# A change to a kernel

A Trainium2 kernel in raw Bass. Each change is traced through the code before it is run; then its result is given, and at the end why.

## The inputs

From the reference program:

~~~python
D_MODEL = 1024
BATCH = 1
SEQ = 128
DEPTH = 1
DEC_BATCH = 1
DEC_SEQ = 1024
PAST_LEN = 128
GRID_W = 64
H_A = 8
DK_A = 128
DV_A = 128
D_QK = H_A * DK_A
D_VA = H_A * DV_A
CHUNK = 64
CONV_K = 4
CONV_PAD_L = 2
D_B = 1024
NB_B = 8
BW_B = D_B // NB_B
LRU_C = 8.0
EPS = 1e-6
OFF_QKV = 2 * D_QK + D_VA
OFF_ZA = OFF_QKV + D_VA
OFF_XB = OFF_ZA + D_B
OFF_ZB = OFF_XB + D_B
IN_COLS = OFF_ZB + 4 * H_A
kernel_name = 'hybrid_gdn_rglru_prefix_diffusion_step'
~~~

The reference program's inputs, by name, type and shape:

~~~text
x_prompt: float32 [1, 128, 1024]
x_sample: float32 [1, 1024, 1024]
state_a_fwd: float32 [1, 1, 8, 128, 128]
state_a_bwd: float32 [1, 1, 8, 128, 128]
state_b_fwd: float32 [1, 1, 1024]
state_b_bwd: float32 [1, 1, 1024]
c: float32 [1, 1024]
c_ctx: float32 [1024]
norm_w: float32 [1, 1024]
w_mod: float32 [1, 1024, 3072]
b_mod: float32 [1, 3072]
w_in: float32 [1, 1024, 6176]
conv_a_w: float32 [1, 4, 3072]
conv_a_b: float32 [1, 3072]
a_log_fwd: float32 [1, 8]
dt_bias_fwd: float32 [1, 8]
a_log_bwd: float32 [1, 8]
dt_bias_bwd: float32 [1, 8]
onorm_a_w: float32 [1, 128]
conv_b_w: float32 [1, 4, 1024]
conv_b_b: float32 [1, 1024]
lru_wa_fwd: float32 [1, 8, 128, 128]
lru_ba_fwd: float32 [1, 1024]
lru_wx_fwd: float32 [1, 8, 128, 128]
lru_bx_fwd: float32 [1, 1024]
lru_lambda_fwd: float32 [1, 1024]
lru_wa_bwd: float32 [1, 8, 128, 128]
lru_ba_bwd: float32 [1, 1024]
lru_wx_bwd: float32 [1, 8, 128, 128]
lru_bx_bwd: float32 [1, 1024]
lru_lambda_bwd: float32 [1, 1024]
w_proj_a: float32 [1, 1024, 1024]
w_proj_b: float32 [1, 1024, 1024]
w_gate: float32 [1, 1024, 2048]
b_gate: float32 [1, 2048]
w_out: float32 [1, 1024, 1024]
final_norm_w: float32 [1024]
~~~

## The kernel

This version passes the check below. Parts that the changes do not touch are left out, as marked.

~~~python
from contextlib import ExitStack
import concourse.bass as bass
import numpy as np
from concourse import mybir
F32 = mybir.dt.float32
F32R = mybir.dt.float32r
ALU = mybir.AluOpType
ACT = mybir.ActivationFunctionType
AX = mybir.AxisListType
P = 128
D = 1024
KT = D // P
H = 8
CTX, LAT = 128, 1024
TOK = CTX + LAT
NT = TOK // P
TG = 3
NG = NT // TG
GW = TG * P
DIRS = 2
# ... lines 21 to 25 left out
GAP = TAPS - 1
RAW = PAD_L + CTX + GAP + LAT + 1
CONV = RAW - GAP
# ... lines 29 to 35 left out
PB_GATE = PB + 88
# ... lines 37 to 50 left out
class Resident:
    def __init__(self, nc, ctx):
        sb = lambda name, shape, dt=F32: ctx.enter_context(nc.sbuf_tensor(name, shape, dt))
        self.ident = sb("ident", [P, P + 1])
        self.par = sb("par", [P, 3 * P])
        with nc.sbuf_tensor("xt", [P, KT, TOK], F32) as self.xt:
            pass
        self.hhi = sb("h_hi", [P, KT, TOK], F32R)
        with nc.sbuf_tensor("x_rows", [P, NT, D], F32) as self.xin:
            pass
        self.hlo = sb("h_lo", [P, KT, TOK], F32R)
# ... lines 62 to 66 left out
class Shared:
# ... lines 68 to 73 stand in the diff
            pass
        self.dt = sb("d_dt", [P, NI, P])
        flat = self.dt[:, :, :].rearrange("p t c -> p (t c)")
        self.xc = flat[:, 0:CONV]
        self.gw = flat[:, CONV + 1:CONV + 1 + 4 * P].rearrange("p (k n) -> p k n", k=4)
        self.sems = {n: nc.alloc_semaphore("s_" + n) for n in ("w_in0", "w_in1", "gw_in", "oa_store", "st_store")}
# ... lines 80 to 85 left out
def split_product(pe, out, hi, lo, rhi, rlo, k, last, stop=True):
    pe.matmul(out, hi, rhi, start=(k == 0), stop=False)
    pe.matmul(out, hi, rlo, start=False, stop=False)
    return pe.matmul(out, lo, rhi, start=False, stop=(last and stop))
# ... lines 90 to 92 left out
def evacuate_lru(act, rows, src, q):
    g = q % NG
    if q >= NG:
        return act.activation(rows[:, 1, g * GW:(g + 1) * GW], src[:, 0:GW], ACT.Copy)
    if g == 0:
        act.activation(rows[:, 0, PAD_L:PAD_L + CTX], src[:, 0:CTX], ACT.Copy)
    t0 = max(g * GW, CTX)
    r0, r1 = (t0 - CTX) // GRID_W, ((g + 1) * GW - CTX) // GRID_W
    lat = rows[:, 0, PAD_L + LAT0:PAD_L + LAT0 + LAT].rearrange("p (w r) -> p r w", r=GRID_R)
    return act.activation(lat[:, r0:r1, :], src[:, t0 - g * GW:GW].rearrange("p (r w) -> p r w", w=GRID_W), ACT.Copy)
def gate_weights_in(sp, A, W, i):
    for k, name in enumerate(("lru_wa_fwd", "lru_wx_fwd", "lru_wa_bwd", "lru_wx_bwd")):
        sp.dma_start(W.gw[:, k, :], A[name][0, i]).then_inc(W.sems["gw_in"], 16)
def front_stage(nc, R, A, oa, rows, decay_rows, gate_rows, W):
    with ExitStack() as ctx:
        sb = lambda name, shape, dt=F32: ctx.enter_context(nc.sbuf_tensor(name, shape, dt))
        sems = []
        def sem(name):
            sems.append(nc.alloc_semaphore(name))
            return sems[-1]
        B = 32
        Q = P // B
        BB = B * B
        wst, whi, wlo, dt = W.wst[:, 0], W.whi, W.wlo, W.dt
        R.gates = sb("gates", [P, 5, DIRS, H, NT])
        k2 = sb("d_k", [P, 2, CONV])
        q2 = sb("d_q", [P, CONV])
        v2 = sb("d_v", [P, CONV])
        row2 = sb("d_row2", [P, RAW])
        cb_ = sb("d_cb", [P, CONV])
# ... lines 123 to 128 left out
        with nc.sbuf_tensor("wg_hl", [P, KT, 8 * H], F32R) as wghl:
# ... lines 130 to 145 left out
        gu, gw, gl, gr, gt = (qgf[:, 1472 + 144 * i:1616 + 144 * i] for i in range(5))
        temp = W.wst[:, 1].rearrange("p k n -> p (k n)")
        wmod = (flat_of(w1)[:, 0:D], flat_of(w1)[:, D:2 * D], flat_of(w2)[:, 0:D], flat_of(w2)[:, D:2 * D],
# ... lines 149 to 156 stand in the diff
        sct = sb("silu_c_tanh", [P, 2 * KT])
# ... lines 158 to 179 left out
        bank = [ctx.enter_context(nc.psum_tensor(f"db{i}", [P, 512], F32)) for i in range(8)]
        kacc = kq[:, 0:NT, :]
# ... lines 182 to 187 left out
        NF = NG + 1
# ... lines 189 to 192 left out
        S = {n: sem("d_" + n) for n in (
            "w_in", "w_hi", "w_lo",  "proj_mm", "proj_out", "clear", "taps", "tap0", "silu", "sq_q", "ssq_mm", "ssq",
            "kt", "ssk", "kn", "ssk4", "nc", "root", "kk", "u", "bf", "bb", "bin", "uz", "x_set", "t1", "t2",
            "w1d", "w1p", "w2c", "w2p", "w_lod", "tz", "vt_mm", "vt", "kq_mm", "kqt", "mt", "mt_out", "it", "it_out", "eg_in0", "eg_in1",
            "qg", "gr_in", "dsel", "dexp", "st_in", "p1", "vnu", "p2", "vk", "vn", "p3", "st", "st0", "ov",
            "consts_in", "rows_in", "small_in", "rows_zero", "c_in", "c_t", "c_done", "sil_c_t", "silu_c", "ident_in", "wm0", "wm1",
# ... lines 199 to 225 left out
        order = lambda h, s: 3 * h + ((0, 2, 1)[s] if h == 0 else s)
# ... lines 227 to 232 stand in the diff
        for h_ in range(H):
            column_of += ([c * D + (h_ + 1) * P for c in QKV] if h_ < H - 1 else [4 * D, 5 * D]) + [3 * D + h_ * P]
        column_of.append(4 * D + P)
# ... lines 236 to 264 left out
        def gl_rows(n):
            return slice(n * B, n * B + 2)
        def mt_bank(n):
            return bank[(0, 1, 3)[n % NG]]
        def front_sync(sp):
            def load(j):
                if j:
                    low_done(sp, j - 1)
                sp.dma_start(wst[:, :, :], w_in[:, :, column_of[j]:column_of[j] + P]).then_inc(S["w_in"], 16)
# ... lines 274 to 332 left out
            load(2)
            load(3)
            sp.wait_ge(S["dec_copy"], 1)
# ... lines 336 to 370 stand in the diff
                    load(block_of(h, 3))
                sp.wait_ge(S["t2"], h + 1)
                sp.wait_ge(S["t1"], h + 1)
                for d in (1, 0):
                    if d == 0:
                        sp.wait_ge(S["w2c"], (h + 1) * 4)
                        sp.wait_ge(S["w2p"], (h + 1) * 4)
                    src = decay_rows[GR_EXPCUM * DIRS + d, h * NT + 1:(h + 1) * NT, :].rearrange("t p -> (t p)")
                    sp.dma_start(qg[:, d, 1:NT, :].rearrange("p t c -> p (t c)"),
                                 src.unsqueeze(0).broadcast_to([P, LAT])).then_inc(S[f"eg_in{d}"], 16)
                if not last:
                    sp.wait_ge(S["kqt"], (h + 1) * NG * DIRS)
                    decay_in(h + 1)
# ... lines 384 to 390 stand in the diff
                    sp.dma_start(W.wst[:, 1], A["w_gate"][0].rearrange("(k p) n -> p k n", p=P)[:, :, 0:P]
                                 ).then_inc(W.sems["w_in0"], 16)
# ... lines 393 to 400 stand in the diff
                    sp.dma_start(A[name][0, 0, h], state0[:, d, :]).then_inc(S["st_store"], 16)
# ... lines 402 to 409 stand in the diff
            pool.wait_ge(S["clear"], 2)
            for t in range(NT):
                pool.wait_ge(S["x_sq"], t + 1)
                pool.tensor_scalar(ms[:, t:t + 1], ss[:, t:t + 1], 1.0 / D, EPS, ALU.mult, ALU.add).then_inc(S["x_ms"], 1)
                pool.wait_ge(S["x_ms"], t + 1)
                pool.tensor_tensor(rstd[:, t:t + 1], ms[:, t:t + 1], half[:, 0, t:t + 1], ALU.pow
                                   ).then_inc(S["x_rstd"], 1)
# ... lines 417 to 452 left out
            for h in range(H):
# ... lines 454 to 463 left out
                pool.wait_ge(S["bf"], (h + 1) * Q)
                pool.wait_ge(S["bb"], (h + 1) * Q)
                low_done(pool, block_of(h, 1))
                pool.wait_ge(S["ro"], h)
                for b in range(Q):
# ... lines 469 to 474 stand in the diff
                    pool.tensor_copy(dst[bs, ns, bs], src_[bs, :].rearrange("p (b n) -> p n b", n=B)[:, ns, :]
                                     ).then_inc(S[sem], 1)
                fwd, bwd = slice(0, NT), slice(NT, NI)
# ... lines 478 to 487 left out
                if not last:
                    select_decays(h + 1)
                    pool.wait_ge(S["w1d"], (h + 1) * 2)
# ... lines 491 to 496 stand in the diff
        def front_scalar(act):
            def high(j):
                act.wait_ge(S["w_in"], 16 * j + 16)
                if j >= 2:
                    act.wait_ge(S["proj_mm"], (j - 1) * NG)
                act.activation(whi[:, j % 2], wst[:, :, :], ACT.Copy).then_inc(S["w_hi"], 1)
# ... lines 503 to 508 left out
            def evac_lru(j, g, q):
                gi = j * NG + g
                act.wait_ge(S["proj_mm"], gi + 1)
                evacuate_lru(act, rows, bank[6 + gi % 2], q).then_inc(S["proj_out"], 1)
# ... lines 513 to 532 left out
            def z_out(h, g):
                if g == 0:
                    if h < H - 1:
                        act.wait_ge(S["taps"], 3 * h + 4)
                    else:
                        act.wait_ge(S["fin"], h * NF)
                evac(block_of(h, 3), g, row_of(h, 3))
# ... lines 540 to 674 left out
            for h in range(H):
# ... lines 676 to 729 left out
                if not last:
                    first_tap(h + 1, 1)
# ... lines 732 to 737 stand in the diff
                    act.activation(w2[bs, ns, bs], amat[bs, :].rearrange("p (b n) -> p n b", n=B)[:, ns, :], ACT.Copy
                                   ).then_inc(S["w2c"], 1)
                first_block(0, slice(0, NT))
                first_block(1, slice(0, NT))
                act.wait_ge(S["t1"], h + 1)
                act.activation(w1[2 * B:3 * B, NT:NI, 2 * B:3 * B],
# ... lines 744 to 749 stand in the diff
                                   ).then_inc(S["mt_out"], 1)
                first_block(1, slice(NT, NI))
                next_query(h, 2)
                def back_out(level):
                    width = level * B
                    for p, (t0, t1) in reversed(tuple(enumerate(back_parts(level)))):
                        for d in range(DIRS if level < 3 else 1):
                            row0, at = back_row(level, d), back_at(level, d, p)
# ... lines 758 to 760 left out
                            act.activation((w1, w2)[d][row0:row0 + B, d * NT + t0:d * NT + t1, col:col + width],
                                           back_bank(level, d, p)[at:at + B, 0:(t1 - t0) * width].rearrange(
# ... lines 763 to 769 stand in the diff
                        t = step_tile(s, d)
                        if s < STEPS - 1:
                            act.wait_ge(S["vk"], (h * (STEPS - 1) + s) * DIRS + d + 1)
                        else:
                            act.wait_ge(S["p2"], (h * STEPS + s) * DIRS + d + 1)
# ... lines 775 to 778 left out
                    if s == 0:
                        for d in range(DIRS):
                            act.wait_ge(S["p3"], h * (STEPS - 1) * DIRS + d + 1)
                            if h:
                                act.wait_ge(S["st_store"], h * 16 * DIRS)
# ... lines 784 to 791 stand in the diff
                        elif s == 1:
                            silu(h + 1, 0)
                        elif s == 7:
                            silu_value(h + 1, 0)
                        elif s == 8:
# ... lines 797 to 811 stand in the diff
            ones = R.ident[:, P:P + 1]
            def project(j, g, ks=range(KT)):
                gi = j * NG + g
                if ks[0] == 0:
                    if g == 0:
                        low_done(pe, j)
                    if gi > 2 * NG:
                        pe.wait_ge(S["proj_out"], gi - 1)
                ts = slice(g * GW, (g + 1) * GW)
                for k in ks:
                    mm = split_product(pe, proj_bank(gi)[:, 0:GW], whi[:, j % 2, k, :], wlo[:, j % 2, k, :],
                                       R.hhi[:, k, ts], R.hlo[:, k, ts], k, k == KT - 1)
                if ks[-1] == KT - 1:
                    mm.then_inc(S["proj_mm"], 1)
            def turned(out, src, g):
                for t in range(TG * g, TG * (g + 1)):
# ... lines 828 to 835 stand in the diff
            pe.transpose(bank[4][:, 0:2 * KT], crow, R.ident[0:2 * KT, 0:2 * KT]).then_inc(S["c_t"], 1)
# ... lines 837 to 971 left out
            for h in range(H):
# ... lines 973 to 1020 left out
                mm.then_inc(S["ssq_mm"], 1)
                project(block_of(h, 1), 2)
                if not last:
# ... lines 1024 to 1043 stand in the diff
                pe.wait_ge(S["w2c"], h * 4 + 2)
                pe.wait_ge(S["w2p"], h * 4 + 2)
                pe.wait_ge(S["w1d"], (h + 1) * 2)
                pe.wait_ge(S["w1c"], h + 1)
                pe.wait_ge(S["w1p"], h * 5 + 1)
# ... lines 1049 to 1059 left out
                def back(level):
                    width = level * B
                    parts = back_parts(level)
                    for i in range(max(t1 - t0 for t0, t1 in parts)):
                        for p, (t0, t1) in enumerate(parts):
                            if t0 + i >= t1:
                                continue
                            for d in range(DIRS):
                                t, row0, at = t0 + i, back_row(level, d), back_at(level, d, p)
                                col = (4 - level) * B if d == 0 else 0
                                ks = slice(0, P) if level == 3 else (slice(P // 2, P), slice(0, P // 2))[d]
                                mm = pe.matmul(back_bank(level, d, p)[at:at + B, i * width:(i + 1) * width],
                                               umat[ks, t, row0:row0 + B], vinv(d, t)[ks, col:col + width],
# ... lines 1073 to 1080 stand in the diff
                pe.wait_ge(S["w1p"], h * 5 + 2)
# ... lines 1082 to 1108 left out
                for s in range(STEPS):
                    if s:
# ... lines 1111 to 1113 left out
                        for d in range(DIRS):
                            t = step_tile(s, d)
                            if s > 1:
                                pe.wait_ge(S["st"], (h * (STEPS - 2) + s - 2) * DIRS + d + 1)
# ... lines 1118 to 1124 stand in the diff
                            pe.wait_ge(S["vnu"], (h * (STEPS - 1) + s - 1) * DIRS + d + 1)
                            pe.wait_ge(S["vn"], (h * STEPS + s - 1) * DIRS + d + 1)
                        elif d == 0:
                            pe.wait_ge(S["vt"], (h + 1) * NG)
# ... lines 1129 to 1135 stand in the diff
                            pe.wait_ge(S["o0"], h + 1)
# ... lines 1137 to 1140 left out
                    if s < STEPS - 1:
                        for d in range(DIRS):
                            t = step_tile(s, d)
                            pe.wait_ge(S["vk"], (h * (STEPS - 1) + s) * DIRS + d + 1)
# ... lines 1145 to 1154 stand in the diff
                n_own[0] += 1
                ins.then_inc(S["own"], 1)
                dve.wait_ge(S["own"], n_own[0])
# ... lines 1158 to 1353 left out
            for h in range(H):
# ... lines 1355 to 1406 left out
                for k in range(B - 1):
                    solve(k)
                    if not last and k == 12:
# ... lines 1410 to 1416 stand in the diff
                dve.transpose(out=temp[:, :], in_=xmat).then_inc(S["t1"], 1)
# ... lines 1418 to 1424 left out
                for g in range(NG):
                    dve.wait_ge(S["kq_mm"], h * NG + g + 1)
                    for d in range(DIRS):
                        ts = slice(d * NT + TG * g, d * NT + TG * (g + 1))
# ... lines 1429 to 1441 stand in the diff
                    for a in range(TAPS):
# ... lines 1443 to 1449 left out
                for p, (t0, t1) in reversed(tuple(enumerate(back_parts(3)))):
                    row0, at, width = back_row(3, 1), back_at(3, 1, p), 3 * B
# ... lines 1452 to 1456 left out
                for s in range(STEPS):
# ... lines 1458 to 1480 left out
                    if not last:
                        for a, half in (((1, 0), (1, 1)), ((2, 0),), ((2, 1),), ((3, 0),), ((3, 1),))[s] if s < 5 else ():
# ... lines 1483 to 1492 stand in the diff
        sems = []
        def sem(name):
            sems.append(nc.alloc_semaphore(name))
            return sems[-1]
        mixed = sb("mixed", [P, KT, TOK])
# ... lines 1498 to 1511 stand in the diff
            th = eb("l_th", [P, DIRS, CONV])
            z2 = eb("l_z2", [P, TOK])
            zt = eb("l_zt", [P, TOK])
# ... lines 1515 to 1525 left out
        bank = [ctx.enter_context(nc.psum_tensor(f"mb{i}", [P, 512], F32)) for i in range(8)]
# ... lines 1527 to 1533 left out
        HALF = D // 2
        GN = 386
        groups = tuple((min(g * GN, CONV - CONV % 2 + 1 - 384) if g == NG - 1 else g * GN, 384 if g == NG - 1 else GN)
                       for g in range(NG))
# ... lines 1538 to 1544 stand in the diff
            "z2": ("h_lo", KT), "a": ("mod_k", 2 * KT), "th": ("mod_row", 2), "a2": ("h_fa", 2),
# ... lines 1546 to 1553 left out
        was = {n: v for n, (_, v) in reused.items()}
# ... lines 1555 to 1580 left out
        bank_of = lambda p, g: bank[(6 + 3 * (p - turn_of[H - 1]) + g) % 8] if p >= turn_of[H - 1] else bank[
# ... lines 1582 to 1588 stand in the diff
        slot = lambda item: (item + 1) % 2
        out_sem = lambda p: {"x": "xz_out", "z": "xz_out", "g": "gate", "a": "fold", "b": "fold"}[blocks[p][0]]
# ... lines 1591 to 1600 left out
        tok = lambda g: slice(g * GW, (g + 1) * GW)
# ... lines 1602 to 1614 left out
            def load(j):
                if j >= 2:
                    sp.wait_ge(S["w_lo"], was["w_lo"] + j - 1)
                sp.dma_start(wst[:, slot(j), :, :], source(stream[j])).then_inc(S[f"w_in{j % 2}"], 16)
# ... lines 1619 to 1715 left out
        def tail_gpsimd(pool):
# ... lines 1717 to 1723 left out
            for t in range(NT):
# ... lines 1725 to 1731 left out
                if t >= 2:
                    pool.wait_ge(S["fin"], t - 1)
                pool.tensor_tensor(rs[:, c], ms[:, c], mhalf[:, :], ALU.pow).then_inc(S["rs"], 1)
        def tail_scalar(act):
            def high(item):
# ... lines 1737 to 1743 stand in the diff
                    act.wait_ge(S["store"], was["store"] + 16 * H)
                    act.wait_ge(S["gb_out0"], 16 * KT // 2)
                    act.wait_ge(S["gb_out1"], 16 * KT // 2)
                elif item >= NB + KT - 2:
                    act.wait_ge(S["mm"], (item - KT + 1) * NG)
                act.activation(whi_of(item), wst[:, slot(j)], ACT.Copy).then_inc(S["w_hi"], 1)
            def evac(p, g):
# ... lines 1751 to 1760 left out
                elif kind == "g":
# ... lines 1762 to 1765 left out
                    at = PB_GATE + br * KT + m
# ... lines 1767 to 1773 left out
            def branch_high(n):
# ... lines 1775 to 1777 left out
                else:
# ... lines 1779 to 1803 stand in the diff
                p0 = turn_of[i]
                if i:
                    act.wait_ge(S["out"], was["out"] + 2 * i)
                for n in range(NGATE):
                    kind, g = n % 4, n // 4
                    act.wait_ge(S["gate_mm"], i * NGATE + n + 1)
                    at, width = groups[g]
# ... lines 1811 to 1885 left out
        def tail_tensor(pe):
# ... lines 1887 to 1893 left out
            def project(p):
                pe.wait_ge(S["w_lo"], was["w_lo"] + place[p] + 1)
                groups = [(g, (k,)) for k in range(KT) for g in range(NG)] if p in by_channel else [
                    (g, range(KT)) for g in range(NG)]
                for g, ks in groups:
                    if ks[0] == 0:
                        free(bank_of(p, g))
                    if g == 0 and p in (FIRST_A, FIRST_B):
                        pe.wait_ge(S["o_lo"], was["o_lo"] + (p == FIRST_B) * KT + ks[0] + 1)
                    for k in ks:
                        mm = product(p, g, k)
                    if ks[-1] == KT - 1:
                        mm.then_inc(S["mm"], 1)
# ... lines 1907 to 1928 stand in the diff
                if p == FIRST_A + 2:
# ... lines 1930 to 1937 left out
            def output(idx, k):
                t, n = divmod(idx, 2)
                ts, ns = slice(t * P, (t + 1) * P), slice(n * HALF, (n + 1) * HALF)
# ... lines 1941 to 1955 left out
        def tail_vector(dve):
            n_own = [0]
            def link(ins):
                n_own[0] += 1
# ... lines 1960 to 1966 stand in the diff
                                                   in1=xc, op0=ALU.mult, op1=ALU.add)
                    if k < TAPS - 1:
                        link(ins)
                ins.then_inc(S["taps"], 1)
# ... lines 1971 to 1978 left out
            def row_low(i):
                dve.wait_ge(S["xc_hi"], was["xc_hi"] + i + 1)
                dve.tensor_tensor(xcl, xc, xch.bitcast(F32), ALU.subtract).then_inc(S["xc_lo"], 1)
# ... lines 1982 to 1989 stand in the diff
                if i:
                    dve.wait_ge(S["taps"], was["taps"] + i)
                for d in range(DIRS):
                    dve.scalar_tensor_tensor(out=tg[:, 2 * d + 1, :], in0=tg[:, 2 * d + 1, :], scalar=1.0,
                                             in1=xc, op0=ALU.add, op1=ALU.mult).then_inc(S["p"], 1)
# ... lines 1995 to 2105 left out
def build(nc, A):
    oa = nc.dram_tensor("branch_a", (D, TOK), F32, kind="Internal").ap()
    ob = nc.dram_tensor("branch_b", (D, TOK), F32, kind="Internal").ap()
    gb = nc.dram_tensor("merge_gates_b", (D, TOK), F32, kind="Internal").ap()
    decay_rows = nc.dram_tensor("decay_rows", (2 * DIRS, HT, P), F32, kind="Internal").ap()
    gate_rows = nc.dram_tensor("gate_rows", (2, D), F32, kind="Internal").ap()
    with ExitStack() as ctx:
        R = Resident(nc, ctx)
        rows = ctx.enter_context(nc.sbuf_tensor("padded_rows", [P, 2, RAW], F32))
        W = Shared(nc, ctx)
        F, x1_out, front_sems, front = front_stage(nc, R, A, oa, rows, decay_rows, gate_rows, W)
# ... lines 2117 to 2145 left out
_OUTS = [("y_prompt", (1, CTX, D)), ("y_sample", (1, LAT, D)), ("new_af", (1, 1, H, P, P)), ("new_ab", (1, 1, H, P, P)),
         ("new_bf", (1, 1, D)), ("new_bb", (1, 1, D))]
# ... lines 2148 to 2154 stand in the diff
        arrays[f"in_{name}"] = a
        args[name] = nc.dram_tensor(f"in_{name}", a.shape, mybir.dt.from_np(a.dtype), kind="ExternalInput").ap()
    arrays["in_consts"] = constants()
    args["consts"] = nc.dram_tensor("in_consts", (P, NM * P), F32, kind="ExternalInput").ap()
    for name, shape in _OUTS:
# ... lines 2160 to 2163 left out
~~~

## The check

Each version is built for the chip and then run in the instruction-level simulator with its race detector on. The run must end, and the outputs must be finite and agree with the reference within bounds. A version can fail by a data race, a semaphore race, a deadlock, NaN or inf, wrong values, a read of memory that it has not written, or a refusal by the build. The simulator fills memory that was never written with NaN and refuses most reads of bytes that still belong to an earlier tile.

## Change 1, to the kernel above

~~~diff
--- before.py
+++ after.py
@@ -68,6 +68,14 @@
     def __init__(self, nc, ctx):
         sb = lambda name, shape, dt=F32: ctx.enter_context(nc.sbuf_tensor(name, shape, dt))
         self.wst = sb("w", [P, 2, KT, P])
+        with (nc.sbuf_tensor("w_mod_third", [P, 3, D], F32) as self.third,
+              nc.sbuf_tensor("b_mod_third", [P, D // 4], F32) as self.third_b,
+              nc.sbuf_tensor("mod_third", [P, D // 4], F32) as self.third_row):
+            pass
+        xcs = sb("l_xc_split", [P, 2, CONV], F32R)
+        self.xch, self.xcl = xcs[:, 0, :], xcs[:, 1, :]
+        self.gwh, self.gwl = sb("l_gw_hi", [P, 4, P], F32R), sb("l_gw_lo", [P, 4, P], F32R)
+        sb("third_pad", [P, 3 * D + D // 2 - 2 * CONV - 8 * P])
         self.whi = sb("w_hi", [P, 2, KT, P], F32R)
         self.wlo = sb("w_lo", [P, 2, KT, P], F32R)
         with nc.sbuf_tensor("o_w_hi4", [P, D], F32R) as self.hi4, nc.sbuf_tensor("o_w_lo4", [P, D], F32R) as self.lo4:
@@ -149,8 +157,9 @@
                 flat_of(kn)[:, 0:D], flat_of(vt)[:, 0:D], temp[:, 0:D], cb_[:, 0:D],
                 q2[:, 0:D], k2[:, 0, 0:D], k2[:, 1, 0:D], v2[:, 0:D], kqf[:, 640:640 + D],
                 flat_of(kn)[:, 0:D], flat_of(vt)[:, 0:D], cb_[:, 0:D])
-        wlast = (k2[:, 0, 0:D], v2[:, 0:D], cb_[:, 0:D])
-        NL = len(wlast)
+        wlast = (*(W.third[:, n, :] for n in range(3)), k2[:, 0, 0:D], v2[:, 0:D], cb_[:, 0:D],
+                 W.third[:, 0, :], W.third[:, 1, :])
+        NL = 3
         modrow = row2[:, 200:712].rearrange("p (a c) -> p a c", a=2)
         crow = row2[0:2 * KT, 720:848]
         sc = sb("silu_c", [P, 2, KT])
@@ -227,6 +236,7 @@
         QKV = (1, 2, 0)
         PRE, PERW = 3, 4
         X1 = PRE + PERW * (H - 1) + 3
+        S.update(xc_hi=S["x_rstd"], xc_lo=S["x_n"], gw_hi=S["x_t"], gw_lo=S["x_e"])
         STEPS = NT
         block_of = lambda h, c: PRE + PERW * h + (c if h < H - 1 or c < 2 else 2)
         column_of = [D, 0, 2 * D]
@@ -336,35 +346,41 @@
             sp.dma_start(decay_rows.rearrange("a r p -> r a p"), dec_rows).then_inc(S["dec_out"], 16)
             sp.wait_ge(S["dec_out"], 16)
             decay_in(0)
-            def gate_rows_in(ks):
-                for k in ks:
-                    if k == 0:
-                        sp.wait_ge(S["taps"], 3 * H)
-                    elif k == 1:
-                        sp.wait_ge(S["vt_mm"], H * NG)
-                    elif k == 2:
-                        sp.wait_ge(S["ssq_mm"], H)
-                    else:
-                        sp.wait_ge(S["gl_mm"], k - NL + 1)
-                    sp.dma_start(wlast[k % NL], A["w_mod"][0, k * P:(k + 1) * P, 2 * D:3 * D]
-                                 ).then_inc(S[f"gl_in{k % NL}"], 16)
+            def third_in(k):
+                if k == 3:
+                    sp.wait_ge(S["taps"], 3 * H)
+                elif k == 4:
+                    sp.wait_ge(S["vt_mm"], H * NG)
+                elif k == 5:
+                    sp.wait_ge(S["ssq_mm"], H)
+                elif k > 5:
+                    sp.wait_ge(S["gl_mm"], k - 5)
+                    sp.wait_ge(S[f"gl_in{k % NL}"], 32)
+                sp.dma_start(wlast[k], A["w_mod"][0, k * P:(k + 1) * P, 2 * D:3 * D]).then_inc(S[f"gl_in{k % NL}"], 16)
+            def third_bias_in():
+                for i in range(Q):
+                    at = 2 * D + i * D // 4
+                    sp.dma_start(W.third_b[gl_rows(i), :], A["b_mod"][0:1, at:at + D // 4].broadcast_to([2, D // 4])
+                                 ).then_inc(S["gl_bias"], 16)
             for h in range(H):
                 last = h == H - 1
                 state_in(h)
                 load(block_of(h, 1))
                 if not last:
                     load(block_of(h, 2))
+                if h == H - 2:
+                    for k in range(3):
+                        third_in(k)
+                    third_bias_in()
                 if last:
-                    gate_rows_in((0, 1))
                     load(block_of(h, 3))
-                    gate_rows_in((2,))
+                    third_in(3)
+                    third_in(4)
+                    third_in(5)
                     store_branch(h - 1)
-                    gate_rows_in(range(3, KT))
-                    sp.wait_ge(S["gl_mm"], 6)
-                    for n in range(2):
-                        sp.dma_start(wlast[2][gl_rows(n), n * 512:(n + 1) * 512],
-                                     A["b_mod"][0:1, 2 * D + n * 512:2 * D + (n + 1) * 512].broadcast_to([2, 512])
-                                     ).then_inc(S["gl_bias"], 16)
+                    third_in(6)
+                    third_in(7)
+                    load(X1)
                 else:
                     if h:
                         store_branch(h - 1)
@@ -384,7 +400,6 @@
                 if not last:
                     load(block_of(h + 1, 0))
                 else:
-                    load(X1)
                     sp.wait_ge(S["w1d"], H * 2)
                     sp.wait_ge(S["w1p"], H * 5)
                     sp.wait_ge(S["w1c"], H)
@@ -393,8 +408,8 @@
                     sp.wait_ge(S["kqt"], H * NG * DIRS)
                     gate_weights_in(sp, A, W, 0)
                     sp.wait_ge(S["gl_row"], 2)
-                    for n in range(2):
-                        sp.dma_start(gate_rows[:, n * 512:(n + 1) * 512], wlast[0][gl_rows(n), n * 512:(n + 1) * 512]
+                    for i in range(Q):
+                        sp.dma_start(gate_rows[:, i * D // 4:(i + 1) * D // 4], W.third_row[gl_rows(i), :]
                                      ).then_inc(S["gl_out"], 16)
                 sp.wait_ge(S["st0"], (h + 1) * DIRS)
                 for d, name in enumerate(("new_af", "new_ab")):
@@ -402,8 +417,9 @@
             low_done(sp, X1)
             sp.dma_start(W.wst[:, 0], w_in[:, :, 5 * D + P:5 * D + 2 * P]).then_inc(W.sems["w_in1"], 16)
             store_branch(H - 1)
-            sp.wait_ge(S["gl_out"], 32)
+            sp.wait_ge(S["gl_out"], 16 * Q)
         def front_gpsimd(pool):
+            pool.memset(W.third_b[:, :], 0.0)
             pool.memset(rows_in_, 0.0).then_inc(S["rows_zero"], 1)
             pool.memset(half[:, 0, :], -0.5).then_inc(S["clear"], 1)
             pool.memset(half[:, 1, :], 0.5).then_inc(S["clear"], 1)
@@ -469,6 +485,11 @@
                     bs = slice(b * B, (b + 1) * B)
                     pool.memset(umat[bs, :, bs], 0.0).then_inc(S["uz"], 1)
                 pool.wait_ge(S["uz"], (h + 1) * Q)
+                if last:
+                    pool.wait_ge(S["gl_bias"], 16 * Q)
+                    pool.wait_ge(S["gl_row"], 1)
+                    pool.tensor_tensor(W.third_row[:, :], W.third_row[:, :], W.third_b[:, :], ALU.add).then_inc(S["gl_row"], 1)
+                    pool.wait_ge(S["gl_row"], 2)
                 pool.wait_ge(S["t2"], h + 1)
                 def block(dst, src_, sem, b, ns):
                     bs = slice(b * B, (b + 1) * B)
@@ -491,6 +512,8 @@
                     clear_tail(h + 1)
                     low(block_of(h + 1, 0))
                 else:
+                    pool.wait_ge(S["w1p"], H * 5)
+                    pool.wait_ge(S["w2p"], H * 4)
                     low(X1)
             pool.wait_ge(S["osum"], H)
             pool.tensor_tensor(ro[:, :], osum[:, :], half[:, 0, :], ALU.pow).then_inc(S["ro"], 1)
@@ -732,6 +755,10 @@
                 high(block_of(h, 3))
                 next_query(h, 0)
                 next_query(h, 1)
+                if last:
+                    act.wait_ge(S["gl_mm"], KT)
+                    act.activation(W.third_row[:, :], bank[3][:, 0:D // 4], ACT.Copy).then_inc(S["gl_row"], 1)
+                    z_out(h, 0)
                 act.wait_ge(S["t2"], h + 1)
                 def first_block(b, ns):
                     bs = slice(b * B, (b + 1) * B)
@@ -744,6 +771,8 @@
                                temp[2 * B:3 * B, :].rearrange("p (b n) -> p n b", n=B)[:, NT:NI, :], ACT.Copy
                                ).then_inc(S["w1c"], 1)
                 first_block(0, slice(NT, NI))
+                if last:
+                    high(X1)
                 for g in range(NG):
                     act.wait_ge(S["mt"], h * NG + g + 1)
                     act.activation(umat[:, TG * g:TG * (g + 1), :], v3(mt_bank(g)[:, 0:GW]), ACT.Copy
@@ -763,7 +792,7 @@
                                                "p (t c) -> p t c", c=width), ACT.Copy).then_inc(S["it_out"], 1)
                 back_out(1)
                 back_out(2)
-                z_out(h, 0)
+                z_out(h, 1 if last else 0)
                 back_out(3)
                 for s in range(STEPS):
                     for d in range(DIRS):
@@ -784,8 +813,8 @@
                             act.activation(state0[:, d, :], bank[2 + 2 * d][:, P:2 * P], ACT.Copy).then_inc(S["st0"], 1)
                         act.wait_ge(S["ov"], (h * STEPS + 1) * DIRS)
                         act.activation(kacc[:, 0, :], bank[0][:, 0:P], ACT.Copy).then_inc(S["o0"], 1)
-                    if s == (0 if last else 4):
-                        high(X1 if last else block_of(h + 1, 0))
+                    if s == 4 and not last:
+                        high(block_of(h + 1, 0))
                     if not last:
                         if s == 0:
                             first_tap(h + 1, 2)
@@ -797,15 +826,20 @@
                             silu_value(h + 1, 1)
                         for n in range(*((0, 0), (0, 0), (0, 2), (2, 7), (7, 8), (8, 14), (14, NI), (0, 0), (0, 0))[s]):
                             decays(h + 1, n)
-                    if s == STEPS // 2:
-                        z_out(h, 1)
+                    if s == (1 if last else STEPS // 2):
+                        z_out(h, 2 if last else 1)
+                    elif last and s == 2:
+                        act.wait_ge(S["xtaps"], 1)
+                        act.activation(W.xch, W.xc, ACT.Copy).then_inc(S["xc_hi"], 1)
+                    elif last and s == 3:
+                        act.wait_ge(W.sems["gw_in"], 64)
+                        act.activation(W.gwh[:, :, :], W.gw[:, :, :], ACT.Copy).then_inc(S["gw_hi"], 1)
                     elif last and s == STEPS - 1:
-                        z_out(h, 2)
+                        evac_lru(X1, 0, 0)
             branch_sums(H - 1)
             z_silu(H - 1)
             branch_scale(H - 1)
-            act.wait_ge(S["xtaps"], 1)
-            for g in range(2):
+            for g in range(1, NG):
                 evac_lru(X1, g, g)
         def front_tensor(pe):
             ident = R.ident[:, 0:P]
@@ -828,8 +862,7 @@
                     mm = pe.transpose(out[:, t % TG * P:(t % TG + 1) * P], src(t), ident)
                 return mm
             def branch_turned(h, g, out):
-                if g == 0:
-                    pe.wait_ge(S["kacc"], (h + 1) * NT)
+                pe.wait_ge(S["kacc"], h * NT + TG * (g + 1))
                 turned(out, lambda t: kacc[:, t, :], g).then_inc(S["ot"], 1)
             pe.wait_ge(S["ident_in"], 16)
             pe.wait_ge(S["c_in"], 32)
@@ -1024,20 +1057,38 @@
                     for g in range(NG):
                         project(block_of(h, 2), g)
                 else:
-                    pe.wait_ge(S["proj_out"], block_of(h, 3) * NG)
-                    for k in range(KT):
+                    pe.wait_ge(S["fin"], h * NF)
+                    def third(k):
                         pe.wait_ge(S[f"gl_in{k % NL}"], 16 * (k // NL + 1))
-                        for n in range(2):
-                            mm = pe.matmul(bank[6 + n][gl_rows(n), :], sc[:, :, k], wlast[k % NL][:, n * 512:(n + 1) * 512],
+                        for i in range(Q):
+                            mm = pe.matmul(bank[3][gl_rows(i), 0:D // 4], sc[:, :, k], wlast[k][:, i * D // 4:(i + 1) * D // 4],
                                            start=(k == 0), stop=(k == KT - 1))
                         mm.then_inc(S["gl_mm"], 1)
+                    for k in range(6):
+                        third(k)
                 units = [(g, k) for g in range(NG) for k in range(KT)]
-                shares = (0, 8, 2, 2, 1, 1, 1, 1, 2, 1, 1, 2, 1, 1) if last else (4, 2, 2, 3, 2, 2, 2, 1, 1, 1, 1, 1, 1, 1)
+                lru_shares = (1, 1, 1, 1, 1, 1, 1, 1, 0)
+                shares = (14, 2, 3, 3, 2) if last else (4, 2, 2, 3, 2, 2, 2, 1, 1, 1, 1, 1, 1, 1)
                 def fill(n):
                     first = sum(shares[:n])
                     for g, k in units[first:first + shares[n]]:
                         project(block_of(h, 3), g, (k,))
-                fill(0)
+                def scan_fill(s):
+                    if not last:
+                        return fill(5 + s)
+                    first = sum(lru_shares[:s])
+                    for k in range(first, first + lru_shares[s]):
+                        project(X1, 0, (k,))
+                if last:
+                    for g, k in units[0:6]:
+                        project(block_of(h, 3), g, (k,))
+                    third(6)
+                    third(7)
+                    for g, k in units[6:14]:
+                        project(block_of(h, 3), g, (k,))
+                    pe.wait_ge(S["gl_row"], 1)
+                else:
+                    fill(0)
                 pe.wait_ge(S["uz"], (h + 1) * Q)
                 if h:
                     pe.wait_ge(S["fin"], h * NF)
@@ -1073,8 +1124,6 @@
                                                start=True, stop=True)
                                 if t == t1 - 1:
                                     mm.then_inc(S["it"], 1)
-                if last:
-                    pe.wait_ge(S["gl_row"], 2)
                 fill(1)
                 pe.wait_ge(S["mt_out"], (h + 1) * NG)
                 pe.wait_ge(S["kqt"], h * NG * DIRS + 2 * DIRS)
@@ -1118,7 +1167,7 @@
                             pe.matmul(bank[2 + 2 * d][:, 0:P], key(t), state[:, d, :], start=True, stop=True
                                       ).then_inc(S["p1"], 1)
                     if s:
-                        fill(5 + s)
+                        scan_fill(s)
                     for d in range(DIRS):
                         t = step_tile(s, d)
                         if s:
@@ -1129,7 +1178,7 @@
                         pe.matmul(bank[3 + 2 * d][:, 0:P], vinv(d, t), vnu[:, d, :] if s else vt[:, t, :],
                                   start=True, stop=True).then_inc(S["p2"], 1)
                     if s == 0:
-                        fill(5 + s)
+                        scan_fill(s)
                     else:
                         if s == 1:
                             pe.wait_ge(S["qg"], (h + 1) * DIRS)
@@ -1145,10 +1194,11 @@
                             pe.matmul(bank[2 + 2 * d][:, P:2 * P], kn[:, t, :], vk[:, d, :], start=True, stop=True
                                       ).then_inc(S["p3"], 1)
                     outputs(s)
-            for g in range(2):
-                project(X1, g)
+            project(X1, 1)
+            project(X1, 2, range(0, 5))
             for g, b in enumerate((3, 0, 1)):
                 branch_turned(H - 1, g, bank[b])
+            project(X1, 2, range(5, KT))
         def front_vector(dve):
             n_own = [0]
             def link(ins):
@@ -1410,7 +1460,7 @@
                         low(block_of(h, 2))
                     elif h and k in (13, 14, 15):
                         branch_out(h - 1, k - 13)
-                    elif k == 26:
+                    elif k == (22 if last else 26):
                         low(block_of(h, 3))
                 dve.transpose(out=amat.rearrange("p (c n) -> p c n", n=B),
                               in_=xmat.rearrange("p (i c) -> p c i", c=B)).then_inc(S["t2"], 1)
@@ -1429,13 +1479,6 @@
                         dve.tensor_tensor(kq[:, ts, :], v3(bank[(4, 5, 2)[g]][:, 0:GW]), dt[:, ts, :], ALU.mult
                                           ).then_inc(S["kqt"], 1)
                 query_norms(h)
-                if last:
-                    dve.wait_ge(S["gl_mm"], KT)
-                    dve.wait_ge(S["gl_bias"], 32)
-                    for n in range(2):
-                        ns = slice(n * 512, (n + 1) * 512)
-                        dve.tensor_tensor(wlast[0][gl_rows(n), ns], bank[6 + n][gl_rows(n), :], wlast[2][gl_rows(n), ns],
-                                          ALU.add).then_inc(S["gl_row"], 1)
                 if not last:
                     conv(h + 1, 0, range(1, TAPS))
                 else:
@@ -1483,10 +1526,15 @@
                             value_tap(h + 1, a, half)
                 if not last:
                     conv(h + 1, 2, range(1, TAPS))
+            dve.wait_ge(S["xc_hi"], NT + 1)
+            dve.tensor_tensor(W.xcl, W.xc, W.xch.bitcast(F32), ALU.subtract).then_inc(S["xc_lo"], 1)
+            dve.wait_ge(S["gw_hi"], NT + 1)
+            dve.wait_ge(S["gl_out"], 16 * Q)
+            dve.tensor_tensor(W.gwl[:, :, :], W.gw[:, :, :], W.gwh[:, :, :].bitcast(F32), ALU.subtract).then_inc(S["gw_lo"], 1)
             norms(H - 1)
             for g in range(NG):
                 branch_out(H - 1, g)
-        return S, X1 * NG + 2, sems, (front_sync, front_gpsimd, front_scalar, front_tensor, front_vector)
+        return S, (X1 + 1) * NG, sems, (front_sync, front_gpsimd, front_scalar, front_tensor, front_vector)
 def tail_stage(nc, R, A, oa, ob, gb, gate_rows, rows, W, F, x1_out):
     with ExitStack() as ctx:
         sb = lambda name, shape, dt=F32: ctx.enter_context(nc.sbuf_tensor(name, shape, dt))
@@ -1498,14 +1546,10 @@
         wst, whi, wlo, xc, gw = W.wst, W.whi, W.wlo, W.xc, W.gw
         with nc.sbuf_tensor("l_tg", [P, 4, CONV], F32) as tg:
             pass
+        xch, xcl, gwh, gwl = W.xch, W.xcl, W.gwh, W.gwl
         m_in = sb("m_in", [P, 2, TOK])
         hi5, lo5 = sb("o_w_hi5", [P, D], F32R), sb("o_w_lo5", [P, D], F32R)
         sb("l_pad", [P, 4 * CONV - 2 * TOK - 2 * D])
-        with ExitStack() as early:
-            eb = lambda name, shape, dt=F32R: early.enter_context(nc.sbuf_tensor(name, shape, dt))
-            xcs = eb("l_xc_split", [P, 2, CONV])
-            gwh, gwl = eb("l_gw_hi", [P, 4, P]), eb("l_gw_lo", [P, 4, P])
-        xch, xcl = xcs[:, 0, :], xcs[:, 1, :]
         with ExitStack() as early:
             eb = lambda name, shape: early.enter_context(nc.sbuf_tensor(name, shape, F32))
             a = eb("l_a", [P, DIRS, CONV])
@@ -1538,7 +1582,7 @@
         NGATE = 4 * NG
         S = {n: sem("t_" + n) for n in (
             "mm", "xz_out", "gate", "gate_t", "fold", "nb", "scaled", "gb_out0", "gb_out1", "o_in0", "o_in1", "o_in2",
-            "x_in0", "x_in1", "store0", "store1", "x1_mm", "gate_mm", "o_mm", "own", "fin")}
+            "x_in0", "x_in1", "store0", "store1", "gate_mm", "o_mm", "own", "fin")}
         reused = {
             "w_hi": ("x_sq", NT), "w_lo": ("x_ms", NT), "xc_hi": ("x_rstd", NT), "xc_lo": ("x_n", NT),
             "gw_hi": ("x_t", NT), "gw_lo": ("x_e", NT), "taps": ("h_f", KT + 4), "z_t": ("h_hi", KT + 4),
@@ -1582,7 +1626,7 @@
             (6, 7, 0, 1, 2, 3, 4, 5, 6, 7, 0, 1)[3 * (p - turn_of[turn_at(p)]) + g]]
         turn_at = lambda p: max(i for i in range(H) if turn_of[i] <= p)
         gate_bank = lambda n: bank[(2 + n) % 6]
-        moved = lambda n: n - (NG - 1)
+        moved = lambda n: n - NG
         nth = lambda p: (blocks[p][0] in "xz") + sum(b[0] in ("xz" if blocks[p][0] in "xz" else blocks[p][0] if blocks[p][0] == "g" else "ab")
                             for b in blocks[:p])
         out_count = lambda p, g: moved(nth(p) * NG + g + 1) if blocks[p][0] in "xz" else nth(p) * NG + g + 1
@@ -1737,7 +1781,7 @@
                 j = place[item]
                 act.wait_ge(S[f"w_in{j % 2}"], 16 * (j // 2 + 1))
                 if item == 1:
-                    act.wait_ge(S["x1_mm"], 1)
+                    act.wait_ge(F["proj_mm"], x1_out)
                 elif 2 <= item < NB:
                     act.wait_ge(S["mm"], (item - 1) * NG)
                 elif item == NB:
@@ -1779,25 +1823,15 @@
                     act.wait_ge(S["mm"], (FIRST_B if n >= KT else FIRST_A) * NG)
                 act.activation(R.hhi[:, n % KT, :], ost[n % NO], ACT.Copy).then_inc(S["o_hi"], 1)
             def row_high(i):
-                if i:
-                    act.wait_ge(S["taps"], was["taps"] + i)
-                else:
-                    act.wait_ge(S["st_store"], 16 * DIRS * H)
+                act.wait_ge(S["taps"], was["taps"] + i)
                 act.activation(xch, xc, ACT.Copy).then_inc(S["xc_hi"], 1)
             def gate_high(i):
-                if i:
-                    act.wait_ge(S["taps"], was["taps"] + i)
-                else:
-                    act.wait_ge(F["ot"], H * NG)
+                act.wait_ge(S["taps"], was["taps"] + i)
                 act.wait_ge(S["gw_in"], i * 64 + 64)
                 act.activation(gwh[:, :, :], gw[:, :, :], ACT.Copy).then_inc(S["gw_hi"], 1)
-            row_high(0)
-            gate_high(0)
             act.wait_ge(F["fin"], H * (NG + 1))
-            act.wait_ge(F["gl_out"], 32)
+            act.wait_ge(F["gl_out"], 64)
             high(0)
-            act.wait_ge(S["x1_mm"], 1)
-            evacuate_lru(act, rows, bank[7], 2).then_inc(S["xz_out"], 1)
             z_tanh(0)
             high(1)
             for i in range(H):
@@ -1907,22 +1941,20 @@
                         used[bank_of(p, g).name] = (out_sem(p), out_count(p, g))
                     elif p in (FIRST_A - 1, FIRST_B - 1, NB - 1) and g == NG - 1:
                         mm.then_inc(S["tile"], 1)
-            pe.wait_ge(F["proj_out"], x1_out)
-            for k in range(KT):
-                mm = split_product(pe, bank[7][:, 0:GW], whi[:, 0, k, :], wlo[:, 0, k, :], R.hhi[:, k, tok(2)],
-                                   R.hlo[:, k, tok(2)], k, k == KT - 1)
-            mm.then_inc(S["x1_mm"], 1)
-            used[bank[7].name] = ("xz_out", 1)
             for i in range(H):
                 pe.wait_ge(S["xc_lo"], was["xc_lo"] + i + 1)
                 pe.wait_ge(S["gw_lo"], was["gw_lo"] + i + 1)
                 for n in range(NGATE):
                     kind, g = n % 4, n // 4
                     at, width = groups[g]
+                    if i == 0 and n == 1:
+                        pe.wait_ge(F["fin"], H * (NG + 1))
                     free(gate_bank(n))
                     split_product(pe, gate_bank(n)[:, 0:width], gwh[:, kind, :], gwl[:, kind, :],
                                   xch[:, at:at + width], xcl[:, at:at + width], 0, True).then_inc(S["gate_mm"], 1)
                     used[gate_bank(n).name] = ("gate_t", i * NGATE + n + 1)
+                if i == 0:
+                    pe.wait_ge(F["proj_out"], x1_out)
                 for p in range(turn_of[i], turn_of[i + 1]):
                     project(p)
             for p in range(FIRST_A, NB):
@@ -1960,7 +1992,10 @@
                 ins.then_inc(S["own"], 1)
                 dve.wait_ge(S["own"], n_own[0])
             def convolve(i):
-                dve.wait_ge(S["xz_out"], moved((2 * i - 1) * NG))
+                if i == 1:
+                    dve.wait_ge(F["proj_out"], x1_out)
+                else:
+                    dve.wait_ge(S["xz_out"], moved((2 * i - 1) * NG))
                 link(dve.tensor_scalar(xc, raw[:, 0:CONV], par(0, i), par(4, i), ALU.mult, ALU.add))
                 for k in range(1, TAPS):
                     ins = dve.scalar_tensor_tensor(out=xc, in0=raw[:, k:k + CONV], scalar=par(k, i),
@@ -1982,8 +2017,6 @@
             def gate_low(i):
                 dve.wait_ge(S["gw_hi"], was["gw_hi"] + i + 1)
                 dve.tensor_tensor(gwl[:, :, :], gw[:, :, :], gwh[:, :, :].bitcast(F32), ALU.subtract).then_inc(S["gw_lo"], 1)
-            row_low(0)
-            gate_low(0)
             z_gate(0)
             for i in range(H):
                 dve.wait_ge(S["gate_t"], i * NGATE + NGATE)
@@ -2148,7 +2181,7 @@
 def kernel(**inputs):
     import concourse.bacc as _bacc
     from concourse.bass_utils import run_bass_kernel_spmd as _run
-    nc = _bacc.Bacc("TRN2", target_bir_lowering=False, num_devices=1)
+    nc = _bacc.Bacc("TRN2", target_bir_lowering=False, num_devices=1, dynamic_dma_scratch_size=2048)
     arrays, args = {}, {}
     for name in _INS:
         a = np.ascontiguousarray(inputs[name])
~~~

### Trace

1. The hunks in order.
- Shared: a region of `third` [P,3,D], `third_b` and `third_row` (256 columns each), overlaid by `xcs`, `gwh`, `gwl` and a pad.
- `wlast` becomes eight entries; `NL = 3` stays.
- S gains `xc_hi`, `xc_lo`, `gw_hi`, `gw_lo` as aliases of `x_rstd`, `x_n`, `x_t`, `x_e`.
- Sync: `third_in`, `third_bias_in`, an earlier `load(X1)`, four `gate_rows` stores.
- Pool: memset of `third_b`, the bias add, two waits before `low(X1)`.
- Scalar: `third_row` from bank 3, earlier `z_out` and `high(X1)`, the splits `xch` and `gwh`, three LRU evacuations.
- Tensor: `third(k)` into bank 3 over four quadrants, new shares, X1 in the scan, per-group `kacc` wait.
- Vector: the gate-row add goes; `xcl` and `gwl` come.
- Tail: `x1_mm`, first row and gate splits and the last X1 group go; `moved` is n - 3; waits on `F["proj_out"]`.
- Build: scratch size 2048.

2. Does the overlay fit? CONV = 2+128+1024+1 = 1155. Columns: xcs 2310, gwh and gwl 1024, pad 3584-3334 = 250, so the total matches 3072+512. That adds about 14336 bytes in front, and if the scratch was the 16 KiB carveout named by the Trainium skill's SBUF page, going to 2048 returns exactly 14336. The whole total cannot be formed from the printed lines.

3. Can `xch` or `gwl` overwrite live third data? `xch` covers columns 0 to 1154 (`third` 0 and 1), `xcl` the next 1155 (1 and 2), `gwh` about 2310 to 2821 (`third` 2), and `gwl` about 2822 to 3333, which reaches `third_b` and a few columns of `third_row`. Scalar passes `act.wait_ge(S["gl_mm"], KT)` before its `xch` and `gwh` writes, so all weight reads have ended. `xcl` follows `xc_hi`. For `gwl`, `dve.wait_ge(S["gl_out"], 16 * Q)` needs all four stores, which follow `gl_row` 2, the end of the Pool add. The overlay is ordered.

4. Are the third matmuls legal? `sc[:, :, k]` gives two columns, and the output is rows 32i to 32i+1, columns 0 to 255 of bank 3. The four groups sit in different quadrants. The Trainium skill on PSUM says first_mm clears bits per bank and quadrant, so four open groups do not clear each other. The Scalar copy reads all 128 partitions; the unneeded rows hold what was written to bank 3 before (in earlier heads already `p2` writes 0:P on all partitions, and `mt_bank(2)` is bank 3, written to GW). `third_b` is memset whole, so the add reads written bytes. Only two rows per quadrant are stored.

5. Can bank 3 collide? PE waits `fin` h*NF before third(0), Scalar reads after gl_mm 8, and PE waits `gl_row` 1 before the mt products. The order holds on both sides.

6. Is there a cycle around gl_mm? Scalar waits for 8 before `z_out(h, 0)`. PE issues third 0 to 5, units 0 to 5, third 6 and 7, then units 6 to 13. Units 0 to 13 are g=0 complete and six of g=1; neither needs z_out. `third_in(6)` needs gl_mm 1 and `third_in(7)` gl_mm 2, both given by third(0) and third(1). `high(block_of(h, 3))` precedes the Scalar wait, and Vector issues its low at k = 22. Shares sum to 14+2+3+3+2 = 24. g=2 needs the evacuation of g=0, which precedes the t2 wait. No cycle appears.

7. X1 = 3+28+3 = 34. `high(34)` waits proj_mm 33*3 = 99, which is blocks 0 to 32, all before the fill. `load(X1)` follows third_in(7) and low_done of 33. project(X1, 0) is spread over eight scan steps and ends at s = 7; its evacuation comes at s = 8, after the xtaps wait at s = 2. The counts total 35*3 = 105, equal to `(X1 + 1) * NG`, and `moved` subtracts three.

8. The gl_in semaphores. Entry k increments `gl_in{k % NL}`, so gl_in0 carries k = 0, 3, 6. Before, k = 3 was issued only after `sp.wait_ge(S["gl_mm"], k - NL + 1)`, that is gl_mm 1, which follows PE's wait for gl_in0 16. So one transfer at a time used the semaphore. What replaces it? k = 0, 1, 2 are issued at h = 6. At h = 7, `third_in(3)` waits only for taps 24, `third_in(4)` for vt_mm, `third_in(5)` for ssq_mm. Is gl_in0 ≥ 16 known at that point?

9. The only printed waiter on gl_in0 at 16 is `pe.wait_ge(S[f"gl_in{k % NL}"], 16 * (k // NL + 1))` in third(0), in head 7. taps 24 is the convolution for head 7, whose printed part runs at the end of Vector's head 6 and reads nothing from W.third. `ssq_mm` 8 for k = 5 comes on PE just before third(0), so it does not carry that wait either. Sync's own printed waits between name t1, t2, kqt, w2c and the like. No printed edge carries k = 0's completion to k = 3's issue by a wait on gl_in0.

10. With k = 0 and k = 3 both open on gl_in0, third(0)'s wait for 16 can be met by increments of k = 3, or by a mixture. The Trainium skill on DMA says completion is not FIFO per issuing engine and warns that two DMAs in flight on one semaphore can fill each other's count. The same holds for gl_in1 with k = 1 and 4, and gl_in2 with 2 and 5. Elapsed time makes the bad mix unlikely in values, but it is not an order.

11. For k = 6 and 7 the code has `sp.wait_ge(S[f"gl_in{k % NL}"], 32)`, which closes the matching pair 3/6 and 4/7. The branches for 3, 4, 5 have no such wait for 16.

12. The remaining places. third_bias waits only for the full 64 of four DMAs, which is sound; gl_out likewise. x_rstd, x_n, x_t and x_e reach NT + 1 only after their NT front counts. The per-group `kacc` wait rests on the order of branch_scale, which is left out.

13. Weighing: layout, bank 3, counts and progress hold on the printed lines. The unordered increments on gl_in0 to gl_in2 are the one fault found, present on every schedule as a missing order, and they would be met at third(0) of the last head. The forecast is a semaphore race; the doubt is whether a left-out edge or the detector's treatment of one queue orders the two transfers.

Verdict before the run: it fails with a semaphore race (chance of passing: 36 in 100).

### Result

The version passed the check. It also gave the right result on a Trainium2 chip.

## Why change 1 passed

A near version read memory that it had not written, or went out of bounds:

~~~text
RuntimeError: Attempt to read data for psum tensor mb6 (id: 15) accessed memory that's potentially conflicting with
  - db6 (line 184, 
~~~

From that version to this one (the hunks that bear on the fault; 7 others are left out):

~~~diff
--- before.py
+++ after.py
@@ -823,10 +829,17 @@
                     if s == (1 if last else STEPS // 2):
                         z_out(h, 2 if last else 1)
+                    elif last and s == 2:
+                        act.wait_ge(S["xtaps"], 1)
+                        act.activation(W.xch, W.xc, ACT.Copy).then_inc(S["xc_hi"], 1)
+                    elif last and s == 3:
+                        act.wait_ge(W.sems["gw_in"], 64)
+                        act.activation(W.gwh[:, :, :], W.gw[:, :, :], ACT.Copy).then_inc(S["gw_hi"], 1)
+                    elif last and s == STEPS - 1:
+                        evac_lru(X1, 0, 0)
             branch_sums(H - 1)
-            act.wait_ge(S["xtaps"], 1)
-            evac_lru(X1, 0, 0)
             z_silu(H - 1)
             branch_scale(H - 1)
-            evac_lru(X1, 1, 1)
+            for g in range(1, NG):
+                evac_lru(X1, g, g)
         def front_tensor(pe):
             ident = R.ident[:, 0:P]
@@ -1183,8 +1195,9 @@
                                       ).then_inc(S["p3"], 1)
                     outputs(s)
-            for g in (1, 2):
-                project(X1, g)
+            project(X1, 1)
+            project(X1, 2, range(0, 5))
             for g, b in enumerate((3, 0, 1)):
                 branch_turned(H - 1, g, bank[b])
+            project(X1, 2, range(5, KT))
         def front_vector(dve):
             n_own = [0]
@@ -1514,8 +1527,13 @@
                 if not last:
                     conv(h + 1, 2, range(1, TAPS))
+            dve.wait_ge(S["xc_hi"], NT + 1)
+            dve.tensor_tensor(W.xcl, W.xc, W.xch.bitcast(F32), ALU.subtract).then_inc(S["xc_lo"], 1)
+            dve.wait_ge(S["gw_hi"], NT + 1)
+            dve.wait_ge(S["gl_out"], 16 * Q)
+            dve.tensor_tensor(W.gwl[:, :, :], W.gw[:, :, :], W.gwh[:, :, :].bitcast(F32), ALU.subtract).then_inc(S["gw_lo"], 1)
             norms(H - 1)
             for g in range(NG):
                 branch_out(H - 1, g)
-        return S, X1 * NG + 2, sems, (front_sync, front_gpsimd, front_scalar, front_tensor, front_vector)
+        return S, (X1 + 1) * NG, sems, (front_sync, front_gpsimd, front_scalar, front_tensor, front_vector)
 def tail_stage(nc, R, A, oa, ob, gb, gate_rows, rows, W, F, x1_out):
     with ExitStack() as ctx:
@@ -1613,5 +1627,5 @@
         turn_at = lambda p: max(i for i in range(H) if turn_of[i] <= p)
         gate_bank = lambda n: bank[(2 + n) % 6]
-        moved = lambda n: n - (NG - 1)
+        moved = lambda n: n - NG
         nth = lambda p: (blocks[p][0] in "xz") + sum(b[0] in ("xz" if blocks[p][0] in "xz" else blocks[p][0] if blocks[p][0] == "g" else "ab")
                             for b in blocks[:p])
@@ -1810,23 +1824,13 @@
                 act.activation(R.hhi[:, n % KT, :], ost[n % NO], ACT.Copy).then_inc(S["o_hi"], 1)
             def row_high(i):
-                if i:
-                    act.wait_ge(S["taps"], was["taps"] + i)
-                else:
-                    act.wait_ge(S["st_store"], 16 * DIRS * H)
+                act.wait_ge(S["taps"], was["taps"] + i)
                 act.activation(xch, xc, ACT.Copy).then_inc(S["xc_hi"], 1)
             def gate_high(i):
-                if i:
-                    act.wait_ge(S["taps"], was["taps"] + i)
-                else:
-                    act.wait_ge(F["ot"], H * NG)
+                act.wait_ge(S["taps"], was["taps"] + i)
                 act.wait_ge(S["gw_in"], i * 64 + 64)
                 act.activation(gwh[:, :, :], gw[:, :, :], ACT.Copy).then_inc(S["gw_hi"], 1)
-            row_high(0)
-            gate_high(0)
             act.wait_ge(F["fin"], H * (NG + 1))
             act.wait_ge(F["gl_out"], 64)
             high(0)
-            act.wait_ge(F["proj_mm"], x1_out + 1)
-            evacuate_lru(act, rows, bank[6], 2).then_inc(S["xz_out"], 1)
             z_tanh(0)
             high(1)
@@ -1938,5 +1942,4 @@
                     elif p in (FIRST_A - 1, FIRST_B - 1, NB - 1) and g == NG - 1:
                         mm.then_inc(S["tile"], 1)
-            used[bank[6].name] = ("xz_out", 1)
             for i in range(H):
                 pe.wait_ge(S["xc_lo"], was["xc_lo"] + i + 1)
@@ -1988,5 +1993,8 @@
                 dve.wait_ge(S["own"], n_own[0])
             def convolve(i):
-                dve.wait_ge(S["xz_out"], moved((2 * i - 1) * NG))
+                if i == 1:
+                    dve.wait_ge(F["proj_out"], x1_out)
+                else:
+                    dve.wait_ge(S["xz_out"], moved((2 * i - 1) * NG))
                 link(dve.tensor_scalar(xc, raw[:, 0:CONV], par(0, i), par(4, i), ALU.mult, ALU.add))
                 for k in range(1, TAPS):
~~~

The riskiest move is the third group of block X1. Its gi is 34*3+2 = 104, so `bank[6 + gi % 2]` is bank 6, called db6 in the front and mb6 in the tail.

The near version let the front multiply into db6, and the tail read it with `evacuate_lru(act, rows, bank[6], 2)`. Its message names that pair, a read of mb6 conflicting with db6. The instruction is not printed, but this removed line is the differing line that reads tail bank 6, so it is the likely one. The message decides the rule for this pair: the simulator refuses most reads through a tensor whose bytes still belong to another. The earlier kernel was safe because the tail made that product itself, in its own bank 7.

Here `for g in range(1, NG):` with `evac_lru(X1, g, g)` empties db6 under its own name. The front returns `(X1 + 1) * NG` = 105, and `moved` drops three.

Three lines carry the order across. `project(X1, 2, range(0, 5))` first waits `proj_out` 103, so group 0 has left bank 6. The tail's `pe.wait_ge(F["proj_out"], x1_out)` holds block products until all 105 evacuations are done, and `convolve(1)` waits for the same count before reading the rows.

The trace in hindsight. Step 13's verdict, drawn from steps 8 to 10, was false. It took "No printed edge carries k = 0's completion to k = 3's issue" as a missing order, although the printed code is partial; the pass shows that the check raised no race there. Whether an unseen wait or the detector's treatment of the queue explains it is not known. On the printed lines, the passing version issues k = 3 without a wait on gl_in0 for 16. The DMA page's warning about two transfers in flight on one semaphore stands; whether it applies to these transfers is not settled by the one correct chip run, and no run shown here forces those completions to interleave.

Step 7 counted X1 to 105 but stopped before asking which tensor name holds group 2 and who reads it. The front's "db" and the tail's "mb" allocations, `evac_lru`'s bank index and the removed tail evacuation are all printed, and would have shown the riskiest hand-over closed.

To carry over. When work moves across a boundary where the same PSUM banks are allocated again under new names, check that each result is read through the tensor that was written, and that the new owner waits for the last such read.
